# A change to a kernel

A Trainium2 kernel in Tile. Each change is traced through the code before it is run; then its result is given, and at the end why.

## The inputs

From the reference program:

~~~python
D_MODEL = 1024
BATCH = 1
SEQ = 512
DEPTH = 1
EPS = 1e-6
CONV_CH = D_MODEL
CONV_K = 31
CONV_PAD = (CONV_K - 1) // 2
ATTN_HEADS = 8
ATTN_DH = 64
ATTN_QK = ATTN_HEADS * 2 * ATTN_DH
ATTN_V = ATTN_HEADS * 2 * ATTN_DH
Q_BLOCK = 128
SGU_WIDTH = D_MODEL
SGU_GROUPS = 8
SGU_GROUP_DIM = SGU_WIDTH // SGU_GROUPS
CHUNK = 128
N_BRANCH = 3
D_FF = 4 * D_MODEL
COL_SIZES = (CONV_CH, CONV_CH, ATTN_QK, ATTN_QK, ATTN_V, SGU_WIDTH, SGU_WIDTH, N_BRANCH * D_MODEL)
SPLITS = tuple(int(s) for s in np.cumsum(COL_SIZES)[:-1])
W_IN_COLS = int(sum(COL_SIZES))
kernel_name = "hybrid_conv_diffattn_sgu_encoder"
_first_inputs = setup_inputs
_narrow_inputs = setup_inputs
~~~

The reference program's inputs, by name, type and shape:

~~~text
x: float32 [1, 512, 1024]
norm_mix_pre: float32 [1, 1024]
norm_mix_post: float32 [1, 1024]
w_in: float32 [1, 1024, 10240]
b_gate: float32 [1, 3072]
conv_w: float32 [1, 31, 1024]
conv_b: float32 [1, 1024]
conv_ln_g: float32 [1, 1024]
conv_ln_b: float32 [1, 1024]
lam_q1: float32 [1, 64]
lam_k1: float32 [1, 64]
lam_q2: float32 [1, 64]
lam_k2: float32 [1, 64]
subln_g: float32 [1, 128]
sgu_ln_g: float32 [1, 1024]
sgu_ln_b: float32 [1, 1024]
sgu_w: float32 [1, 8, 128, 128]
sgu_b: float32 [1, 8, 128]
w_proj_conv: float32 [1, 1024, 1024]
w_proj_attn: float32 [1, 1024, 1024]
w_proj_sgu: float32 [1, 1024, 1024]
w_out: float32 [1, 1024, 1024]
norm_ffn_pre: float32 [1, 1024]
norm_ffn_post: float32 [1, 1024]
w_ffn_up: float32 [1, 1024, 4096]
w_ffn_down: float32 [1, 4096, 1024]
~~~

## The kernel

This version passes the check below.

~~~python
from contextlib import ExitStack
import concourse.bass as bass
import concourse.tile as tile
from concourse import mybir
from concourse.masks import make_identity
from concourse._compat import with_exitstack
F32 = mybir.dt.float32
F32R = mybir.dt.float32r
AF = mybir.ActivationFunctionType
ALU = mybir.AluOpType
AX = mybir.AxisListType
PSUM = bass.MemoryType.PSUM
DRAM = bass.MemoryType.DRAM
P = 128
S = 512
D = 1024
KT = D // P
TT = S // P
H = 8
DFF = 4096
FT = DFF // P
CK = 31
PAD = 15
EPS = 1e-6
LAM_INIT = 0.2
SCALE = 64 ** -0.5
BIG = 2.0 ** 64
LATE = {1: [2], 3: [3], 5: [4], 6: [5], 7: [6, 7]}
AHEAD = 5
CONVG = 11
NORM = 1
TURN = {(2, 2): 0, (3, 2): 1, 1: 2, 2: 3}
W0AT = 1
LOWP = 3000
SHIFT = 112
ZA, ZB, QO, KO, VO, SU, SV, GL = 0, 1024, 2048, 3072, 4096, 5120, 6144, 7168
@with_exitstack
def encoder_layer(ctx: ExitStack, tc: tile.TileContext, a: dict, out: bass.AP):
    nc = tc.nc
    vec, act, pool = nc.vector, nc.scalar, nc.gpsimd
    class pe:
        @staticmethod
        def matmul(*args, **kw):
            return tc.keep_in_program_order(nc.tensor.matmul(*args, **kw))
        @staticmethod
        def transpose(*args, **kw):
            return tc.keep_in_program_order(nc.tensor.transpose(*args, **kw))
    def mk(name, bufs=1, **kw):
        return tc.tile_pool(name=name, bufs=bufs, reuse_waits="tile", **kw)
    def f32(ap):
        return ap.bitcast(F32)
    def split_psum(hi, lo, ps):
        act.activation(hi, ps, AF.Copy)
        return vec.tensor_tensor(lo, ps, f32(hi), op=ALU.subtract)
    x = a["x"]
    wv = {n: a[n].rearrange("(kt p) c -> p kt c", p=P)
          for n in ("w_in", "w_proj_conv", "w_proj_attn", "w_proj_sgu", "w_out", "w_ffn_up", "w_ffn_down")}
    def cols(n, c0):
        return wv[n][:, :, c0:c0 + P]
    def rows(n, k0, c0):
        return wv[n][:, k0:k0 + 2, c0:c0 + 512]
    def rows4(n, k0, c0):
        return wv[n][:, k0:k0 + 4, c0:c0 + 256]
    specs = []
    late = {h: [] for h in range(H)}
    late.update(LATE)
    GLU_LATE = sum(len(l) for l in late.values())
    for c in range(KT - GLU_LATE):
        specs += [cols("w_in", ZB + c * P), cols("w_in", ZA + c * P)]
    def spec_v(pr):
        return [rows4("w_in", k, VO + pr * 256) for k in (0, 4)]
    def spec_qk(h):
        return [cols("w_in", QO + h * P), cols("w_in", KO + h * P)]
    specs += spec_v(0) + spec_qk(0)
    for h in range(H):
        if h + 1 < H:
            specs += spec_qk(h + 1)
        if h % 2 == 0 and h + 2 < H:
            specs += spec_v(h // 2 + 1)
        for c in late[h]:
            specs += [cols("w_in", ZB + c * P), cols("w_in", ZA + c * P)]
    for nh in range(2):
        specs += [rows("w_in", k, SV + nh * 512) for k in range(0, KT, 2)]
    for n in range(KT):
        specs += [cols("w_proj_attn", n * P), cols("w_in", GL + D + n * P)]
    for g in range(KT):
        specs += [cols("w_in", SU + g * P)]
    for n in range(KT):
        specs += [cols("w_proj_sgu", n * P), cols("w_in", GL + 2 * D + n * P)]
    EARLY = 6
    specs += [cols("w_in", GL + n * P) for n in range(EARLY)]
    for n in range(KT):
        specs += [cols("w_in", GL + n * P)] if n >= EARLY else []
        specs += [cols("w_proj_conv", n * P)]
    xp = {"pool": None, "set": range(len(specs) + 4, len(specs) + 9)}
    for nh in range(2):
        specs += [rows("w_out", k, nh * 512) for k in range(0, KT, 2)]
    PLAIN = 4
    for n in range(PLAIN):
        specs += [cols("w_ffn_up", n * P)]
    def pad(stack, name, n):
        stack.enter_context(mk(name)).tile([P, n // 4], F32, tag=name, name=name)
    pad(ctx, "pad0", 384)
    wp = ctx.enter_context(mk("wp"))
    loaded = []
    taken = [0]
    def load_to(n):
        while len(loaded) < min(n, len(specs)):
            if len(loaded) in xp["set"] and xp["pool"] is None:
                break
            src = specs[len(loaded)]
            m = src.shape[2]
            raw = wp.tile([P, 1024], F32, tag="raw", bufs=3, name="w_raw")
            p, n_ = (xp["pool"], 5) if len(loaded) in xp["set"] else (wp, 3)
            hi = p.tile([P, 1024], F32R, tag="hi", bufs=n_, name="w_hi")
            lo = p.tile([P, 1024], F32R, tag="lo", bufs=n_, name="w_lo")
            nc.sync.dma_start(raw.rearrange("p (k c) -> p k c", c=m), src)
            act.activation(hi, raw, AF.Copy)
            vec.tensor_tensor(lo, raw, f32(hi[:, :]), op=ALU.subtract)
            loaded.append((hi.rearrange("p (k c) -> p k c", c=m), lo.rearrange("p (k c) -> p k c", c=m)))
    def take(m=1, ahead=2):
        i = taken[0]
        taken[0] += m
        load_to(i + m + ahead)
        return loaded[i:i + m]
    cp = ctx.enter_context(mk("cp"))
    pad(ctx, "pad1", 448)
    hp = ctx.enter_context(mk("hp"))
    ps = {"pool": None, "a": 4, "b": 4}
    def banks(stack, na):
        ps.update(pool=stack.enter_context(mk(f"ps{na}", space=PSUM)), a=na, b=8 - na)
    def bank(tag):
        return ps["pool"].tile([P, 512], F32, tag=tag, bufs=ps[tag], name=f"ps_{tag}")
    ph = ExitStack()
    banks(ph, 4)
    ident = cp.tile([P, P], F32, tag="ident", name="ident")
    make_identity(nc, ident)
    eps_t = cp.tile([P, 1], F32, tag="eps", name="eps_t")
    pool.memset(eps_t, EPS)
    big = ExitStack()
    cq = big.enter_context(mk("cq"))
    eps_s = cq.tile([P, 1], F32, tag="epss", name="eps_s")
    pool.memset(eps_s, EPS * 2.0 ** -40)
    def bcast(p, tag, src, n):
        t = p.tile([P, n], F32, tag=tag, name=tag)
        pool.dma_start(t, src.partition_broadcast(P))
        return t
    def eps_with(p, ss, scale):
        e = p.tile([P, 1], F32, tag="rs_e", bufs=4, name="rs_e")
        vec.tensor_scalar(e, ss, scale, EPS, op0=ALU.mult, op1=ALU.add)
        return e
    def rstd_of(p, ss, scale, eps=EPS, eps_tile=None, n=1, steps=1):
        v = p.tile([P, n], F32, tag=f"rs_v{n}", bufs=4 if n == 1 else 1, name="rs_v")
        vec.tensor_scalar(v, ss, scale, eps, op0=ALU.mult, op1=ALU.add)
        s = p.tile([P, n], F32, tag=f"rs_s{n}", bufs=4 if n == 1 else 1, name="rs_s")
        act.activation(s, ss, AF.Sqrt, bias=eps_t if eps_tile is None else eps_tile, scale=scale)
        r = p.tile([P, n], F32, tag=f"rs_r{n}", bufs=4 if n == 1 else 1, name="rs_r")
        vec.reciprocal(r, s)
        for _ in range(steps):
            if n == 1:
                vec.scalar_tensor_tensor(s, v, r, r, op0=ALU.mult, op1=ALU.mult)
            else:
                vec.tensor_tensor(s, v, r, op=ALU.mult)
                vec.tensor_tensor(s, s, r, op=ALU.mult)
            vec.tensor_scalar(s, s, -0.5, 1.5, op0=ALU.mult, op1=ALU.add)
            vec.tensor_tensor(r, r, s, op=ALU.mult)
        return r
    def to_T(src, hi, lo, tt):
        for half in range(2):
            b = bank("b")
            for j in range(4):
                kt = half * 4 + j
                pe.transpose(b[:, j * P:(j + 1) * P], src[:, kt * P:(kt + 1) * P], ident)
            b3 = b.rearrange("p (k t) -> p k t", t=P)
            c = slice(half * 4, half * 4 + 4)
            tk = slice(tt * P, (tt + 1) * P)
            ev = act.activation(hi[:, c, tk], b3, AF.Copy)
            vec.tensor_tensor(lo[:, c, tk], b3, f32(hi[:, c, tk]), op=ALU.subtract)
        return ev.ins
    def mm3(o, s, m, first, last):
        pe.matmul(o, s[0], m[0], start=first, stop=False)
        pe.matmul(o, s[0], m[1], start=False, stop=False)
        pe.matmul(o, s[1], m[0], start=False, stop=last)
    def unit_gen(b, w, mov, tk=slice(0, S)):
        for kt in range(KT):
            mm3(b, [t[:, kt] for t in w], [t[:, kt, tk] for t in mov], kt == 0, kt == KT - 1)
            yield
    def run(g):
        for _ in g:
            pass
    def unit(b, w, mov):
        run(unit_gen(b, w, mov))
    def held(name, tag, dt, at=(0, 16)):
        return [hp.tile([P, KT // 2 * S + n], dt, tag=tag + h_, name=name)[:, o:o + KT // 2 * S]
                for h_, n, o in zip("ab", (112, 16), at)]
    class KOf:
        def __init__(self, two):
            self.two = [t.rearrange("p (k s) -> p k s", s=S) for t in two]
        def __getitem__(self, at):
            k = at[1]
            if isinstance(k, slice):
                j = k.start // (KT // 2)
                k = slice(k.start - j * (KT // 2), k.stop - j * (KT // 2))
            else:
                j, k = divmod(k, KT // 2)
            return self.two[j][(at[0], k) + tuple(at[2:])]
    hh = KOf(held("hh", "hh", F32R))
    hl = KOf(held("hl", "hl", F32R))
    with mk("p0") as p0:
        gpre = p0.tile([P, D], F32, tag="gpre", name="gpre")
        act.dma_start(gpre, a["norm_mix_pre"].partition_broadcast(P))
        warm = p0.tile([P, 1], F32, tag="warm", name="warm")
        act.activation(warm, eps_t, AF.Sqrt)
        zero = p0.tile([P, S], F32R, tag="zero", name="zero")
        vec.memset(f32(zero[:, :]), 0.0)
        def keep_warm(n):
            b = bank("b")
            for _ in range(n):
                pe.matmul(b, zero[:, 0:P], zero, start=True, stop=True)
        keep_warm(26)
        xt = []
        for t in range(TT):
            xx = p0.tile([P, D], F32, tag="xx", bufs=4, name="xx")
            nc.sync.dma_start(xx, x[t * P:(t + 1) * P, :])
            xt.append(xx)
            if t == W0AT:
                load_to(1)
        evac = {}
        def norm_x(t):
            sq = p0.tile([P, D], F32, tag="sq", bufs=2, name="sq")
            ss = p0.tile([P, 1], F32, tag="ss", bufs=4, name="ss")
            i = act.activation(sq, xt[t], AF.Square, accum_out=ss)
            if t > 1:
                tc.add_manual_dep(i.ins, evac[t - 2].name, mybir.DependencyInfo(
                    mybir.DependencyClass.NoSync, mybir.DependencyReason.DATA), reason="order")
            r = rstd_of(p0, ss, 1.0 / D)
            hs = p0.tile([P, D], F32, tag="hs", bufs=2, name="hs")
            vec.scalar_tensor_tensor(hs, xt[t], r, gpre, op0=ALU.mult, op1=ALU.mult)
            evac[t] = to_T(hs, hh, hl, t)
        hT = (hh, hl)
        norm_x(0)
        keep_warm(3)
        norm_x(1)
        keep_warm(2)
        first = take(3, 0)
        fb = [bank("a") for _ in first]
        for n, w in enumerate(first):
            if n == 0:
                for i, (sw, m) in enumerate(((0, 0), (1, 0), (0, 1))):
                    for kt in range(KT):
                        pe.matmul(fb[0][:, 0:256], w[sw][:, kt], hT[m][:, kt, 0:256], start=i + kt == 0,
                                  stop=(i, kt) == (2, KT - 1))
            else:
                run(unit_gen(fb[n][:, 0:256], w, hT, slice(0, 256)))
            if n < 2:
                norm_x(2 + n)
        for n, w in enumerate(first):
            run(unit_gen(fb[n][:, 256:512], w, hT, slice(256, 512)))
        rowsrc = [("conv_b", 8), ("conv_ln_g", 8), ("conv_ln_b", 8), ("b_gate", 24), ("subln_g", 1), ("sgu_b", 8)]
        prow = p0.tile([P, P], F32, tag="prow", name="prow")
        pool.memset(prow, 0.0)
        off, col = 0, {}
        for n, k in rowsrc:
            pool.dma_start(prow[off:off + k, :], a[n].rearrange("(r c) -> r c", c=P) if len(a[n].shape) == 1 else a[n])
            col[n] = off
            off += k
        cw = p0.tile([32, D], F32, tag="cw", name="cw")
        pool.memset(cw, 0.0)
        pool.dma_start(cw[0:CK, :], a["conv_w"])
        pcol = cq.tile([P, P], F32, tag="pcol", name="pcol")
        b = bank("b")
        pe.transpose(b[:, 0:P], prow, ident)
        for c in range(KT):
            pe.transpose(b[:, P + c * 32:P + (c + 1) * 32], cw[:, c * P:(c + 1) * P], ident[0:32, 0:32])
        vec.tensor_copy(pcol, b[:, 0:P])
        convw = cq.tile([P, KT, 32], F32, tag="convw", name="convw")
        vec.tensor_copy(convw, b[:, P:P + KT * 32].rearrange("p (k j) -> p k j", j=32))
        def pc(n, i=0):
            return pcol[:, col[n] + i:col[n] + i + 1]
        sub08 = cq.tile([P, 1], F32, tag="sub08", name="sub08")
        vec.tensor_scalar(sub08, pc("subln_g"), 1.0 - LAM_INIT, None, op0=ALU.mult)
    pad(big, "pad2", 160)
    cvp = big.enter_context(mk("cvp"))
    apad = cvp.tile([P, KT, S + 2 * PAD], F32, tag="apad", name="apad")
    pool.memset(apad[:, :, 0:PAD], 0.0)
    pool.memset(apad[:, :, PAD + S:], 0.0)
    pad(big, "pad3", 64)
    mixp = big.enter_context(mk("mixp"))
    def conv_taps():
        for c in range(KT):
            acc = cvp.tile([P, S], F32, tag="acc", name="acc")
            vec.tensor_scalar(acc, apad[:, c, CK - 1:CK - 1 + S], convw[:, c, CK - 1:CK], pc("conv_b", c),
                              op0=ALU.mult, op1=ALU.add)
            yield
            for j in range(CK - 2, -1, -1):
                o = acc if j else apad[:, c, 0:S]
                vec.scalar_tensor_tensor(o, apad[:, c, j:j + S], convw[:, c, j:j + 1], acc,
                                         op0=ALU.mult, op1=ALU.add)
                yield
    taps = conv_taps()
    def conv(n, behind):
        with tc.issue_after(behind.ins):
            keep = tc.cur_priority
            tc.cur_priority = keep + LOWP
            for _ in range(n):
                next(taps, None)
            tc.cur_priority = keep + (tc.cur_priority - keep - LOWP)
    att = ExitStack()
    ap_ = att.enter_context(mk("att"))
    def glu_gate(bb, p):
        sg = p.tile([P, S], F32, tag="e", bufs=4, name="sg")
        act.activation(sg, bb, AF.Sigmoid)
        return sg
    def glu_out(c, ba, sg):
        conv(CONVG, vec.tensor_tensor(apad[:, c, PAD:PAD + S], ba, sg, op=ALU.mult))
    def glu(c, p):
        wb, wa = take(2)
        bb = bank("a")
        yield from unit_gen(bb, wb, hT)
        sg = glu_gate(bb, p)
        ba = bank("a")
        yield from unit_gen(ba, wa, hT)
        glu_out(c, ba, sg)
    glu_out(0, fb[1], glu_gate(fb[0], ap_))
    sg1 = glu_gate(fb[2], ap_)
    (w,) = take(1)
    b = bank("a")
    unit(b, w, hT)
    glu_out(1, b, sg1)
    for c in range(2, KT - GLU_LATE):
        run(glu(c, ap_))
    lam2 = []
    for i in (1, 2):
        lq = bcast(ap_, f"lq{i}", a[f"lam_q{i}"], 64)
        lk = bcast(ap_, f"lk{i}", a[f"lam_k{i}"], 64)
        pr = ap_.tile([P, 64], F32, tag="lpr", name="lpr")
        sm = cq.tile([P, 1], F32, tag=f"lsm{i}", name="lsm")
        vec.tensor_tensor(pr, lq, lk, op=ALU.mult)
        vec.reduce_sum(sm, pr, axis=AX.X)
        e = cq.tile([P, 1], F32, tag=f"le{i}", name="le")
        act.activation(e, sm, AF.Exp)
        lam2.append(e)
    nlam = cq.tile([P, 1], F32, tag="nlam", name="nlam")
    vec.tensor_tensor(nlam, lam2[1], lam2[0], op=ALU.subtract)
    vec.tensor_scalar(nlam, nlam, -LAM_INIT, None, op0=ALU.add)
    dist = ap_.tile([P, 896], F32, tag="dist", bufs=2, name="dist")
    pool.iota(dist, [[-1, 896]], base=384, channel_multiplier=1, allow_small_or_imprecise_dtypes=True)
    al = ap_.tile([P, 896], F32, tag="dist", bufs=2, name="al")
    vec.scalar_tensor_tensor(al, dist, -1.0, dist, op0=ALU.mult, op1=ALU.max)
    ob = mixp.tile([P, TT, H, P], F32, tag="mix", name="ob")
    oss = cq.tile([P, TT, H], F32, tag="oss", name="oss")
    ph.close()
    ph = ExitStack()
    banks(ph, 4)
    def proj_qk(h, got):
        wq, wk = take(2)
        bq = bank("a")
        yield from unit_gen(bq, wq, hT)
        qh = ap_.tile([P, 2, S], F32R, tag="qh", bufs=2, name="qh")
        ql = ap_.tile([P, 2, S], F32R, tag="ql", bufs=2, name="ql")
        for j, (s0, s1) in enumerate(((0, 64), (64, 0))):
            src = bq[s0:s0 + 64, :]
            hi, lo = qh[s0:s0 + 64, j], ql[s0:s0 + 64, j]
            act.activation(hi, src, AF.Copy, scale=-SCALE)
            vec.scalar_tensor_tensor(lo, src, -SCALE, f32(hi), op0=ALU.mult, op1=ALU.subtract)
            nc.sync.dma_start(f32(qh[s1:s1 + 64, j]), f32(qh[s0:s0 + 64, j]))
            nc.sync.dma_start(f32(ql[s1:s1 + 64, j]), f32(ql[s0:s0 + 64, j]))
        bk = bank("a")
        yield from unit_gen(bk, wk, hT)
        kk = ap_.tile([P, 2, S], F32R, tag="kk", bufs=2, name="kk")
        for j, (s0, s1) in enumerate(((0, 64), (64, 0))):
            src = bk[s0:s0 + 64, :]
            act.activation(kk[s0:s0 + 64, j], src, AF.Copy)
            vec.tensor_tensor(kk[s1:s1 + 64, j], src, f32(kk[s0:s0 + 64, j]), op=ALU.subtract)
        got["qk", h] = qh, ql, kk
    def proj_v(pr, got):
        w0, w1 = take(2)
        vh = ap_.tile([P, TT, 256], F32R, tag="vh", bufs=2, name="vh")
        vl = ap_.tile([P, TT, 256], F32R, tag="vl", bufs=2, name="vl")
        for t in range(TT):
            b = bank("a")
            tk = slice(t * P, (t + 1) * P)
            for kt in range(KT):
                mm3(b[:, 0:256], (hh[:, kt, tk], hl[:, kt, tk]), [w[:, kt % 4] for w in (w0, w1)[kt // 4]],
                    kt == 0, kt == KT - 1)
                if kt % 2:
                    yield
            split_psum(vh[:, t], vl[:, t], b[:, 0:256])
        got["v", pr] = vh, vl
    state = {"al": al}
    def head(h, got):
        qh, ql, kk = got["qk", h]
        nal = ap_.tile([P, 896], F32, tag="dist", bufs=2, name="al")
        act.activation(nal, state["al"], AF.Copy, scale=0.5)
        state["al"] = nal
        ath = ap_.tile([P, TT, S], F32R, tag="ath", bufs=1, name="ath")
        atl = ap_.tile([P, TT, S], F32R, tag="atl", bufs=1, name="atl")
        ats = {}
        def scores(q):
            tk = slice(q * P, (q + 1) * P)
            ex = []
            for j in range(2):
                b = bank("b")
                pe.matmul(b, qh[:, j, tk], kk[:, j], start=True, stop=False)
                pe.matmul(b, ql[:, j, tk], kk[:, j], start=False, stop=True)
                m = ap_.tile([P, 1], F32, tag="m", bufs=6, name="m")
                vec.tensor_tensor_reduce(b, b, nal[:, 384 - q * P:896 - q * P], 1.0, 3.0e38,
                                         ALU.add, ALU.min, m)
                e = ap_.tile([P, S], F32, tag="e", bufs=4, name="e")
                l = ap_.tile([P, 1], F32, tag="l", bufs=6, name="l")
                act.activation(e, b, AF.Exp, bias=m, scale=-1.0, accum_out=l)
                r = ap_.tile([P, 1], F32, tag="r", bufs=6, name="r")
                vec.reciprocal(r, l)
                ex.append((e, r))
            c1 = ap_.tile([P, 1], F32, tag="c1", bufs=4, name="c1")
            vec.tensor_tensor(c1, ex[1][1], nlam, op=ALU.mult)
            at = ap_.tile([P, S], F32, tag="at", bufs=4, name="at")
            act.activation(at, ex[0][0], AF.Copy, scale=ex[0][1])
            vec.scalar_tensor_tensor(at, ex[1][0], c1, at, op0=ALU.mult, op1=ALU.add)
            ats[q] = at
        def turn(q):
            tk = slice(q * P, (q + 1) * P)
            b = bank("b")
            for kt in range(TT):
                pe.transpose(b[:, kt * P:(kt + 1) * P], ats[q][:, kt * P:(kt + 1) * P], ident)
            split_psum(ath[:, :, tk], atl[:, :, tk], b.rearrange("p (k t) -> p k t", t=P))
        for step, q in ((scores, 0), (scores, 1), (scores, 2), (scores, 3), (turn, 0), (turn, 1), (turn, 2),
                        (turn, 3)):
            step(q)
            yield
        vh, vl = got["v", h // 2]
        b = bank("b")
        hc = slice((h % 2) * P, (h % 2 + 1) * P)
        for kt in range(TT):
            mm3(b, (vh[:, kt, hc], vl[:, kt, hc]), (ath[:, kt], atl[:, kt]), kt == 0, kt == TT - 1)
        oT = ap_.tile([P, S], F32, tag="oT", bufs=2, name="oT")
        act.activation(oT, b, AF.Copy)
        yield
        b = bank("b")
        for q in range(TT):
            pe.transpose(b[:, q * P:(q + 1) * P], oT[:, q * P:(q + 1) * P], ident)
        junk = ap_.tile([P, P], F32, tag="junk", bufs=2, name="junk")
        vec.tensor_scalar(ob[:, :, h, :], b.rearrange("p (k t) -> p k t", t=P), BIG, -BIG, op0=ALU.min, op1=ALU.max)
        for q in range(TT):
            act.activation(junk, ob[:, q, h], AF.Square, scale=2.0 ** -20, accum_out=oss[:, q, h:h + 1])
    def chain(*gens):
        for g in gens:
            yield from g
    got = {}
    run(proj_v(0, got))
    run(proj_qk(0, got))
    fills, quota = [], []
    for h in range(H):
        n = 0
        if h + 1 < H:
            fills.append(proj_qk(h + 1, got))
            n += 2 * KT
        if h % 2 == 0 and h + 2 < H:
            fills.append(proj_v(h // 2 + 1, got))
            n += 2 * KT
        for c in late[h]:
            fills.append(glu(c, ap_))
            n += 2 * KT
        quota.append(n)
    fill = chain(*fills)
    STEPS = 9
    def go(n):
        for _ in range(n):
            next(fill, None)
    go(AHEAD)
    for h in range(H):
        done = 0
        for i, _ in enumerate(head(h, got)):
            go((i + 1) * quota[h] // STEPS - done)
            done = (i + 1) * quota[h] // STEPS
    run(fill)
    sv_first = take(4)
    att.close()
    ph.close()
    ph = ExitStack()
    banks(ph, 4)
    brp = big.enter_context(mk("brp"))
    sgs = ExitStack()
    sp = sgs.enter_context(mk("sgu"))
    sg_g = bcast(sp, "sg_g", a["sgu_ln_g"], D)
    sg_b = bcast(sp, "sg_b", a["sgu_ln_b"], D)
    gv = [sp.tile([P, D], F32, tag="gv", bufs=4, name="gv") for _ in range(TT)]
    def sv_half(nh, ws, tag):
        bs = [bank(tag) for _ in range(TT)]
        for i, w in enumerate(ws):
            for t in range(TT):
                tk = slice(t * P, (t + 1) * P)
                for k in range(2):
                    kt = 2 * i + k
                    mm3(bs[t], (hh[:, kt, tk], hl[:, kt, tk]), [x_[:, k] for x_ in w], kt == 0, kt == KT - 1)
                yield
        for t in range(TT):
            act.activation(gv[t][:, nh * 512:(nh + 1) * 512], bs[t], AF.Gelu)
    run(sv_half(0, sv_first, "a"))
    oss2 = oss.rearrange("p t h -> p (t h)")
    orr = rstd_of(cq, oss2, 1.0 / P, EPS * 2.0 ** -40, eps_s, TT * H, 2)
    fin = cq.tile([P, TT * H], F32, tag="fin", name="fin")
    vec.tensor_scalar(fin, oss2, 2.0 ** 88, 2.0 ** -20, op0=ALU.is_lt, op1=ALU.mult)
    vec.tensor_tensor(orr, orr, fin, op=ALU.mult)
    bh = brp.tile([P, KT, S], F32R, tag="bh", name="bh")
    bl = brp.tile([P, KT, S], F32R, tag="bl", name="bl")
    fill = sv_half(1, take(4), "b")
    for h in range(H):
        next(fill)
        next(fill)
        b = bank("a")
        for q in range(TT):
            vec.tensor_scalar(ob[:, q, h], ob[:, q, h], orr[:, q * H + h:q * H + h + 1], None, op0=ALU.mult)
            pe.transpose(b[:, q * P:(q + 1) * P], ob[:, q, h], ident)
        act.activation(bh[:, h], b, AF.Copy, scale=sub08)
        vec.scalar_tensor_tensor(bl[:, h], b, sub08, f32(bh[:, h]), op0=ALU.mult, op1=ALU.subtract)
    run(fill)
    gvh = sp.tile([P, TT, D], F32R, tag="gvh", name="gvh")
    gvl = sp.tile([P, TT, D], F32R, tag="gvl", name="gvl")
    def ln_stats(p, parts):
        st = p.tile([P, 2, 6], F32, tag="st", bufs=4, name="st")
        for i, s in enumerate(parts):
            vec.bn_stats(st[:, i], s)
        mv = p.tile([P, 2], F32, tag="mv", bufs=4, name="mv")
        vec.bn_aggr(mv, st)
        r = rstd_of(p, mv[:, 1:2], 1.0)
        nb = p.tile([P, 1], F32, tag="nb", bufs=4, name="nb")
        vec.scalar_tensor_tensor(nb, mv[:, 0:1], -1.0, r, op0=ALU.mult, op1=ALU.mult)
        return mv, r, nb
    def gv_norm(t):
        mv, r, nb = ln_stats(sp, [gv[t][:, 0:512], gv[t][:, 512:1024]])
        act.activation(gv[t], gv[t], AF.Identity, bias=nb, scale=r)
        vec.tensor_tensor(gv[t], gv[t], sg_g, op=ALU.mult)
        vec.tensor_tensor(gv[t], gv[t], sg_b, op=ALU.add)
        act.activation(gvh[:, t], gv[t], AF.Copy)
        vec.tensor_tensor(gvl[:, t], gv[t], f32(gvh[:, t]), op=ALU.subtract)
    mix = mixp.tile([P, KT, S], F32, tag="mix", name="mix")
    def gate(p, wg, bri, n, tag="g", bufs=3):
        bg = bank("a")
        unit(bg, wg, hT)
        g = p.tile([P, S], F32, tag=tag, bufs=bufs, name="g")
        act.activation(g, bg, AF.Sigmoid, bias=pc("b_gate", bri * KT + n))
        return g
    def merge(p, name, mov, bri, first=False, last=None, hook=None, early=()):
        for n in range(KT):
            if n < len(early):
                (wpj,), g = take(1), early[n]
            else:
                if name == "w_proj_conv":
                    wg, wpj = take(2)
                else:
                    wpj, wg = take(2)
                g = gate(p, wg, bri, n)
            bp = bank("a")
            unit(bp, wpj, mov)
            if first:
                done = vec.tensor_tensor(mix[:, n], bp, g, op=ALU.mult)
            else:
                vec.tensor_tensor(g, bp, g, op=ALU.mult)
                done = vec.tensor_tensor(mix[:, n], mix[:, n], g, op=ALU.add)
            if hook:
                hook(n, done)
            if last:
                act.activation(last[0][:, n], mix[:, n], AF.Copy)
                vec.tensor_tensor(last[1][:, n], mix[:, n], f32(last[0][:, n]), op=ALU.subtract)
    ws_t = {}
    def beside_attn(n, i):
        if n < TT:
            gv_norm(n)
            conv(5, i)
        else:
            conv(14, i)
        if n == TT:
            wraw = sp.tile([P, D], F32, tag="gv", bufs=4, name="wraw")
            pool.dma_start(wraw.rearrange("p (g s) -> p g s", s=P), a["sgu_w"].rearrange("g t s -> t g s"))
            ws_t["raw"] = wraw
        if n == 6:
            turn_ws()
    def turn_ws():
        wraw = ws_t["raw"]
        wsh = sp.tile([P, KT, P], F32R, tag="gv", bufs=4, name="wsh")
        wsl = sp.tile([P, KT, P], F32R, tag="gv", bufs=4, name="wsl")
        for half in range(2):
            b = bank("b")
            for j in range(4):
                g = half * 4 + j
                pe.transpose(b[:, j * P:(j + 1) * P], wraw[:, g * P:(g + 1) * P], ident)
            split_psum(wsh[:, half * 4:half * 4 + 4], wsl[:, half * 4:half * 4 + 4],
                       b.rearrange("p (k t) -> p k t", t=P))
        ws_t["s"] = wsh, wsl
    merge(sp, "w_proj_attn", (bh, bl), 1, first=True, hook=beside_attn)
    wsh, wsl = ws_t["s"]
    sh = brp.tile([P, KT, S], F32R, tag="bh", name="sh")
    sl = brp.tile([P, KT, S], F32R, tag="bl", name="sl")
    for g in range(KT):
        (w,) = take(1)
        gc = slice(g * P, (g + 1) * P)
        b = bank("b")
        mm3(b, (wsh[:, g], wsl[:, g]), (gvh[:, :, gc], gvl[:, :, gc]), True, True)
        mx = sp.tile([P, S], F32, tag="g", bufs=3, name="mx")
        act.activation(mx, b, AF.Identity, bias=pc("sgu_b", g))
        bu = bank("a")
        unit(bu, w, hT)
        gu = sp.tile([P, S], F32, tag="g", bufs=3, name="gu")
        act.activation(gu, bu, AF.Gelu)
        b2 = bank("b")
        for n in range(TT):
            pe.transpose(b2[:, n * P:(n + 1) * P], mx[:, n * P:(n + 1) * P], ident)
        vec.tensor_tensor(gu, b2, gu, op=ALU.mult)
        act.activation(sh[:, g], gu, AF.Copy)
        conv(3, vec.tensor_tensor(sl[:, g], gu, f32(sh[:, g]), op=ALU.subtract))
    sgs.close()
    c3 = ExitStack()
    p3 = c3.enter_context(mk("p3"))
    ch = p3.tile([P, KT, S], F32R, tag="ch", name="ch")
    cl = p3.tile([P, KT, S], F32R, tag="cl", name="cl")
    ys = []
    def conv_norm(t):
        bs = [bank("b") for _ in range(2)]
        for c in range(KT):
            pe.transpose(bs[c // 4][:, (c % 4) * P:(c % 4 + 1) * P], apad[:, c, t * P:(t + 1) * P], ident)
        mv, r, nb = ln_stats(p3, bs)
        y = p3.tile([P, D], F32, tag="y", bufs=4, name="y")
        for i in range(2):
            act.activation(y[:, i * 512:(i + 1) * 512], bs[i], AF.Identity, bias=nb, scale=r)
        ys.append(y)
    def conv_silu(c):
        b = bank("b")
        for t in range(TT):
            pe.transpose(b[:, t * P:(t + 1) * P], ys[t][:, c * P:(c + 1) * P], ident)
        f = p3.tile([P, S], F32, tag="g", bufs=3, name="f")
        act.activation(f, b, AF.Silu, bias=pc("conv_ln_b", c), scale=pc("conv_ln_g", c))
        act.activation(ch[:, c], f, AF.Copy)
        vec.tensor_tensor(cl[:, c], f, f32(ch[:, c]), op=ALU.subtract)
    merge(p3, "w_proj_sgu", (sh, sl), 2, hook=lambda n, i: conv(9 if n < KT - 1 else KT * CK, i))
    ga = []
    for n in range(EARLY):
        (wg,) = take(1)
        ga.append(gate(p3, wg, 0, n, "ga", EARLY))
        if NORM <= n < NORM + 2:
            conv_norm(2 * (n - NORM))
            conv_norm(2 * (n - NORM) + 1)
        elif NORM + 2 <= n < NORM + 4:
            for c in range(4 * (n - NORM) - 8, 4 * (n - NORM) - 4):
                conv_silu(c)
    mh = brp.tile([P, KT, S], F32R, tag="bh", name="mh")
    ml = brp.tile([P, KT, S], F32R, tag="bl", name="ml")
    merge(p3, "w_proj_conv", (ch, cl), 0, last=(mh, ml), early=ga)
    c3.close()
    dp = ctx.enter_context(mk("dp", space=DRAM))
    x1d = dp.tile([S, D], F32, name="x1d")
    h2h = KOf(held("h2h", "hh", F32R, (SHIFT, 0)))
    h2l = KOf(held("h2l", "hl", F32R, (SHIFT, 0)))
    with mk("p4") as p4:
        xp["pool"] = p4
        gpost = bcast(p4, "gpost", a["norm_mix_post"], D)
        gpre2 = bcast(p4, "gpre2", a["norm_ffn_pre"], D)
        xr = mixp.tile([P, TT, D], F32, tag="mix", name="xr")
        pool.dma_start(xr, x.rearrange("(t p) c -> p t c", p=P))
        wk = cvp.tile([P, TT, D], F32, tag="apad", name="wk")
        ws = take(4)
        b0 = [bank("a") for _ in range(TT)]
        b1 = [bank("b") for _ in range(TT)]
        def out_mm(bs, t, i, w):
            tk = slice(t * P, (t + 1) * P)
            for k in range(2):
                kt = 2 * i + k
                mm3(bs[t], (mh[:, kt, tk], ml[:, kt, tk]), [x_[:, k] for x_ in w], kt == 0, kt == KT - 1)
        for i, w in enumerate(ws):
            for t in range(TT):
                out_mm(b0, t, i, w)
        ws = take(4)
        h2s = []
        for t in range(TT):
            for i in range(4):
                out_mm(b1, t, i, ws[i])
                if (t, i) in TURN:
                    to_T(h2s[TURN[t, i]], h2h, h2l, TURN[t, i])
            ss = p4.tile([P, 2], F32, tag="ss", bufs=4, name="ss")
            u, jk = wk[:, t], p4.tile([P, D], F32, tag="jk", bufs=3, name="jk")
            act.activation(jk[:, 0:512], b0[t], AF.Square, accum_out=ss[:, 0:1])
            e = eps_with(p4, ss[:, 0:1], 1.0 / D)
            act.activation(jk[:, 512:], b1[t], AF.Square, accum_out=ss[:, 1:2])
            r = rstd_of(p4, ss[:, 1:2], 1.0 / D, e, e)
            for i, bs in enumerate((b0, b1)):
                hf = slice(i * 512, (i + 1) * 512)
                vec.tensor_tensor(u[:, hf], bs[t], gpost[:, hf], op=ALU.mult)
            vec.scalar_tensor_tensor(u, u, r, xr[:, t], op0=ALU.mult, op1=ALU.add)
            nc.sync.dma_start(x1d[t * P:(t + 1) * P, :], u)
            s2 = p4.tile([P, 1], F32, tag="s2", bufs=4, name="s2")
            act.activation(jk, u, AF.Square, accum_out=s2)
            r2 = rstd_of(p4, s2, 1.0 / D)
            vec.scalar_tensor_tensor(jk, u, r2, gpre2, op0=ALU.mult, op1=ALU.mult)
            h2s.append(jk)
        early = take(4)
        eb = [bank("a") for _ in early]
        h2 = (h2h, h2l)
        for n, w in enumerate(early):
            run(unit_gen(eb[n][:, 0:256], w, h2, slice(0, 256)))
            if n in TURN:
                to_T(h2s[TURN[n]], h2h, h2l, TURN[n])
    big.close()
    fp = ctx.enter_context(mk("fp"))
    gpo = bcast(fp, "gpo", a["norm_ffn_post"], D)
    f = fp.tile([P, FT, S], F32, tag="f", name="f")
    blocks = {}
    def load_block(q, name):
        if q < FT // 4:
            i, j = int(name[0]) - 1, int(name[1]) - 1
            p, tag, n_ = (wp, "raw", 3) if name == "12" else (fp, "aq", 6)
            t = p.tile([P, 1024], F32, tag=tag, bufs=n_, name="w_raw")
            nc.sync.dma_start(t.rearrange("p (k c) -> p k c", c=256),
                              rows4("w_ffn_up", 4 * j, q * 512 + i * 256))
            blocks[q, name] = t
    def snap(src, t=None):
        if t is None:
            t = fp.tile([P, S], F32, tag="sn", bufs=4, name="snap")
        order(act.activation(t, src, AF.Copy))
        return t
    for n in ("11", "21", "22", "12"):
        load_block(1, n)
    fp.tile([P, S], F32, tag="sn", bufs=4, name="snap")
    fp.tile([P, S], F32, tag="r", bufs=2, name="r")
    ring = fp.tile([P, 8 * 1024 + P], F32R, tag="ring", name="ring")
    pin = [True]
    def order(i):
        return tc.keep_in_program_order(i) if pin[0] else i
    def half(j, at):
        return ring[:, at + j * 1024:at + (j + 1) * 1024]
    def f_out(n, ts, src, sign):
        order(act.activation(src, src, AF.Relu, scale=sign))
        order(act.activation(f[:, n:n + 2, ts], src.rearrange("p (x t) -> p x t", x=2), AF.Square))
    def plain(n):
        b = eb[n]
        run(unit_gen(b[:, 256:512], early[n], h2, slice(256, 512)))
    def plain_out(n):
        r = fp.tile([P, S], F32, tag="r", bufs=2, name="r")
        order(act.activation(r, eb[n], AF.Relu))
        order(act.activation(f[:, n], r, AF.Square))
    t1, t2 = slice(0, 256), slice(256, 512)
    def quarter(j, ts):
        return [t[:, 4 * j:4 * j + 4, ts] for t in h2]
    sums = []
    for i in range(8):
        sums.append(f[:, 16 + 2 * i:18 + 2 * i].rearrange("p n s -> p (n s)"))
    def q4(t):
        return t.rearrange("p (k s) -> p k s", s=256)
    B = {}
    for i, (j, k) in enumerate(((0, 0), (0, 1), (1, 1), (1, 0))):
        h_, l_ = quarter(j, (t1, t2)[k])
        B[j, k] = sums[i]
    T = {}
    def block(j, k):
        h_, l_ = quarter(j, (t1, t2)[k])
        order(vec.tensor_tensor(q4(B[j, k]), f32(h_), f32(l_), op=ALU.add))
    def side(i):
        if i in (0, 3):
            m, n = ((0, 0), (0, 1)) if i == 0 else ((1, 1), (0, 1))
            order(vec.tensor_tensor(sums[4 + i], B[m], B[n], op=ALU.subtract))
        else:
            order(vec.scalar_tensor_tensor(sums[4 + i], sums[3 + i], -1.0, B[1, 2 - i], op0=ALU.mult,
                                           op1=ALU.subtract))
    def side_hi(i):
        T[i] = q4(half(2 * i, SHIFT)), q4(half(2 * i + 1, SHIFT))
        order(act.activation(half(2 * i, SHIFT), sums[4 + i], AF.Copy))
    def side_lo(i):
        order(vec.tensor_tensor(half(2 * i + 1, SHIFT), sums[4 + i], f32(half(2 * i, SHIFT)), op=ALU.subtract))
    def w_sum(q, i):
        g = lambda n: blocks[q, n]
        if i == 2:
            blocks[q, "x"] = wp.tile([P, 1024], F32, tag="raw", bufs=3, name="w_sum")
            order(vec.tensor_tensor(g("x"), g("21"), g("22"), op=ALU.add))
        elif i in (3, 4):
            order(vec.tensor_tensor(g("x"), g("x"), g("11" if i == 3 else "12"), op=ALU.add))
        elif i == 6:
            order(vec.tensor_tensor(g("21"), g("21"), g("11"), op=ALU.add))
    def w_hi(q, i):
        hi = wp.tile([P, 1024], F32R, tag="hi", bufs=3, name="w_hi")
        lo = wp.tile([P, 1024], F32R, tag="lo", bufs=3, name="w_lo")
        blocks[q, i] = hi, lo, blocks[q, ("11", "12", "x", "x", "x", "22", "21")[i]]
        order(act.activation(hi, blocks[q, i][2], AF.Copy))
    def w_lo(q, i):
        hi, lo, raw = blocks[q, i]
        order(vec.tensor_tensor(lo, raw, f32(hi[:, :]), op=ALU.subtract))
        blocks[q, i] = [t.rearrange("p (k c) -> p k c", c=256) for t in (hi, lo)]
    def operand(q, i):
        w_sum(q, i)
        w_hi(q, i)
        w_lo(q, i)
    def product(o, q, i, m, first):
        w = blocks.pop((q, i))
        for kt in range(4):
            for x_ in range(2):
                xc, oc = slice(x_ * P, (x_ + 1) * P), slice(x_ * 256, (x_ + 1) * 256)
                for p_, (sw, sm) in enumerate(((0, 0), (0, 1), (1, 0))):
                    pe.matmul(o[:, oc], w[sw][:, kt, xc], m[sm][:, kt], start=first and kt + x_ + p_ == 0,
                              stop=kt == 3 and p_ == 2, skip_group_check=True)
    def plus(ps_, t):
        r = fp.tile([P, S], F32, tag="r", bufs=2, name="r")
        order(vec.tensor_tensor(r, ps_, t, op=ALU.add))
        return r
    ORDER = ("p1", "p5", "p6", "p2", "p7", "p4", "p3")
    seq = [("p1", i) for i in range(4)] + [(1, 0), (1, 1)]
    units = iter(range(2, 8))
    for p_ in ("p5", "p6", "p2", "p7"):
        for i in range(4):
            seq.append((p_, i))
            if i % 2 and p_ != "p2":
                seq.append((1, next(units)))
    units = iter(range(5))
    for p_ in ("p4", "p3"):
        for i in range(4):
            seq.append((p_, i))
            if i % 2:
                seq.append((2, next(units)))
    seq += [(2, 4), (2, 5), (2, 6), (2, 7)]
    A_OF = {"p1": (1, 1), "p2": (1, 2), "p3": (1, 2), "p4": (2, 2), "p5": (2, 1), "p6": (2, 1), "p7": (1, 1)}
    B_OF = {"p1": [], "p2": [(2, 1)], "p3": [(2, 2)], "p4": [(2, 1)], "p5": [], "p6": [], "p7": []}
    def fa(j, k, p_):
        n0 = 8 * (k - 1) + 4 * p_
        return f[:, n0:n0 + 4, (j - 1) * 256:j * 256]
    def w_raws(step):
        p_, i = step
        if p_ in B_OF:
            return [rows("w_ffn_down", 8 * (k - 1) + 2 * i, (n - 1) * 512) for k, n in B_OF[p_]]
        return [rows("w_ffn_down", 16 + 2 * i, (p_ - 1) * 512)]
    todo = [r for st in seq for r in w_raws(st)]
    raws = []
    def top_up():
        while todo and len(raws) < 3:
            t = wp.tile([P, 1024], F32, tag="raw", bufs=3, name="w_raw")
            nc.sync.dma_start(t.rearrange("p (k c) -> p k c", c=512), todo.pop(0))
            raws.append(t)
    sums2 = {}
    def sum_at(n, i):
        return sums2[n, i // 2][:, (i % 2) * 1024:(i % 2 + 1) * 1024]
    def load_sum(n, i):
        if i % 2 == 0:
            sums2[n, i // 2] = hp.tile([P, KT // 2 * S + (16 if i else 112)], F32,
                                       tag=("hh" if n == "t1" else "hl") + "ab"[i // 2], name=n)
        nc.sync.dma_start(sum_at(n, i).rearrange("p (k c) -> p k c", c=512),
                          rows("w_ffn_down", *((2 * i, 0) if n == "t1" else (8 + 2 * i, 512))))
    def add_sum(n, i):
        pool.dma_start(sum_at(n, i).rearrange("p (k c) -> p k c", c=512), rows("w_ffn_down", 2 * i, 512),
                       accum_op=ALU.add)
    fparts, wparts = {}, {}
    plain_f = []
    def f_prep(step):
        p_, i = step
        if p_ in A_OF:
            if i % 2:
                return
            h_ = i // 2
            if p_ == "p5":
                vec.tensor_tensor(fa(1, 1, h_), fa(2, 1, h_), fa(1, 1, h_), op=ALU.subtract)
                vec.tensor_tensor(fa(2, 1, h_), fa(2, 1, h_), fa(2, 2, h_), op=ALU.subtract)
            elif p_ == "p6":
                vec.tensor_tensor(fa(2, 1, h_), fa(2, 2, h_), fa(1, 1, h_), op=ALU.subtract)
            elif p_ == "p3":
                vec.tensor_tensor(fa(1, 2, h_), fa(1, 2, h_), fa(2, 1, h_), op=ALU.subtract)
            n = 2 * ORDER.index(p_) + h_
            hi, lo = [q4(half(2 * (n % 4) + x_, 0)) for x_ in range(2)]
            src = fa(*A_OF[p_], h_)
        else:
            if (p_, i) in ((2, 5), (2, 6)):
                hi, lo = [half(2 * (i - 3) + x_, 0) for x_ in range(2)]
            else:
                n = 2 * (((p_ - 1) * 8 + i) % 2)
                hi, lo = plain_f[n:n + 2]
            hi, lo = [t.rearrange("p (k s) -> p k s", s=S) for t in (hi, lo)]
            src = f[:, 16 + 2 * i:18 + 2 * i]
        act.activation(hi, src, AF.Copy)
        vec.tensor_tensor(lo, src, f32(hi), op=ALU.subtract)
        fparts[step if p_ not in A_OF else (p_, i // 2, "f")] = hi, lo
    def w_prep(step):
        p_, i = step
        top_up()
        mine = [raws.pop(0) for _ in w_raws(step)]
        if p_ in ("p1", "p5", "p6", "p4"):
            src = sum_at("t1", i)
            if p_ in ("p6", "p4"):
                vec.tensor_tensor(src, src, mine[0] if mine else sum_at("t3", i), op=ALU.add)
        else:
            src = sum_at("t3", i) if p_ == "p7" else mine[0]
        hi = wp.tile([P, 1024], F32R, tag="hi", bufs=3, name="w_hi")
        lo = wp.tile([P, 1024], F32R, tag="lo", bufs=3, name="w_lo")
        act.activation(hi, src, AF.Copy)
        vec.tensor_tensor(lo, src, f32(hi), op=ALU.subtract)
        wparts[step] = [t.rearrange("p (k c) -> p k c", c=512) for t in (hi, lo)]
        top_up()
    def prep(n):
        if n == 0:
            f_prep(seq[0])
        if n + 1 < len(seq):
            f_prep(seq[n + 1])
        if n < len(seq):
            w_prep(seq[n])
        if n < len(seq) and seq[n][0] in ("p1", "p6"):
            add_sum("t1" if seq[n][0] == "p1" else "t3", seq[n][1])
    block(0, 0)
    block(0, 1)
    side(0)
    block(1, 1)
    side(1)
    block(1, 0)
    plain(0)
    plain_out(0)
    side_hi(0)
    side_lo(0)
    plain(1)
    w_hi(1, 0)
    plain_out(1)
    w_lo(1, 0)
    side(2)
    plain(2)
    w_hi(1, 1)
    plain_out(2)
    side_hi(1)
    w_lo(1, 1)
    w_sum(1, 2)
    side_lo(1)
    plain(3)
    w_hi(1, 2)
    plain_out(3)
    w_lo(1, 2)
    w_sum(1, 3)
    def first(i):
        if i == 0:
            w_hi(1, 3)
            w_lo(1, 3)
            side_hi(2)
            w_sum(1, 4)
        elif i == 1:
            w_hi(1, 4)
        elif i == 2:
            side_lo(2)
            w_lo(1, 4)
            side(3)
            w_hi(1, 5)
            w_lo(1, 5)
            w_sum(1, 6)
            side_hi(3)
            side_lo(3)
        elif i == 3:
            w_hi(1, 6)
        elif i == 4:
            w_lo(1, 6)
            pin[0] = False
    for q in range(1, FT // 4):
        c1, c2 = 4 * q, 4 * q + 2
        def ahead(i):
            if i + 2 < 7:
                if q > 1:
                    operand(q, i + 2)
            elif q + 1 < FT // 4:
                operand(q + 1, i + 2 - 7)
            else:
                prep(i - 5)
        def behind(i):
            if q == 1:
                first(i)
        ahead(0)
        ba = bank("a")
        product(ba, q, 0, quarter(0, t1), True)
        if q == FT // 4 - 1:
            for i in range(2):
                load_sum("t1", i)
        s1 = snap(ba)
        behind(0)
        ahead(1)
        bd = bank("b")
        product(bd, q, 1, quarter(1, t1), True)
        behind(1)
        f_out(c1, t1, plus(bd, s1), 1.0)
        ahead(2)
        load_block(q + 1, "11")
        load_block(q + 1, "21")
        be = bank("a")
        product(be, q, 2, T[0], True)
        se = snap(be)
        behind(2)
        ahead(3)
        product(ba, q, 3, T[1], False)
        sv = snap(ba)
        behind(3)
        load_block(q + 1, "22")
        load_block(q + 1, "12")
        ahead(4)
        product(be, q, 4, quarter(1, t2), False)
        if q == FT // 4 - 1:
            for n, i in (("t1", 2), ("t1", 3), ("t3", 0), ("t3", 1), ("t3", 2), ("t3", 3)):
                if i == 0:
                    top_up()
                load_sum(n, i)
            plain_f += [fp.tile([P, 1024], F32R, tag="aq", bufs=6, name="f_part") for _ in range(4)]
        f_out(c1, t2, plus(be, sv), 1.0)
        behind(4)
        ahead(5)
        bc = bank("b")
        product(bc, q, 5, T[2], True)
        sc = snap(bc)
        ahead(6)
        product(ba, q, 6, T[3], False)
        f_out(c2, t1, plus(ba, sc), -1.0)
        f_out(c2, t2, plus(ba, se), -1.0)
    ss = cp.tile([P, TT, 2], F32, tag="fss", name="fss")
    es = []
    bd = [bank("a") for _ in range(2)]
    be = [bank("b") for _ in range(2)]
    ba = [bank("a") for _ in range(2)]
    bc = [bank("b") for _ in range(2)]
    BANKS = {"p1": bd, "p2": bd, "p5": be, "p3": be, "p6": ba, "p7": ba, "p4": bc, 1: bd + bc, 2: be + ba}
    begun = set()
    def mm(step, t):
        p_, i = step
        w = wparts[step]
        b = BANKS[p_][t]
        key = (id(b), p_ == 2)
        start = (p_ == 2 and t > 1 and key not in begun) or not any(k[0] == id(b) for k in begun)
        begun.add(key)
        for k in range(2):
            if p_ in A_OF:
                m = [x_[:, 2 * (i % 2) + k, t * P:(t + 1) * P] for x_ in fparts[p_, i // 2, "f"]]
            else:
                m = [x_[:, k, t * P:(t + 1) * P] for x_ in fparts[step]]
            for c_, (sf, sw) in enumerate(((0, 0), (0, 1), (1, 0))):
                pe.matmul(b, m[sf], w[sw][:, k], start=start and k + c_ == 0, stop=k == 1 and c_ == 2,
                          skip_group_check=True)
    fix = {}
    def finish(nh, t, xs=None):
        hf = slice(nh * 512, (nh + 1) * 512)
        src = BANKS[nh + 1][t]
        jk = fp.tile([P, S], F32, tag="r", bufs=2, name="jk")
        if (nh, t) in fix:
            k_, op = fix[nh, t]
            vec.tensor_tensor(jk, src, k_, op=op)
            src, jk = jk, k_
        act.activation(jk, src, AF.Square, accum_out=ss[:, t, nh:nh + 1])
        vec.tensor_tensor(us[t // 2][:, t % 2, hf], src, gpo[:, hf], op=ALU.mult)
        if nh == 0:
            es.append(eps_with(cp, ss[:, t, 0:1], 1.0 / D))
            return
        r = rstd_of(cp, ss[:, t, 1:2], 1.0 / D, es[t], es[t])
        for e, i in ((nc.sync, 0), (act, 1)):
            hf = slice(i * 512, (i + 1) * 512)
            vec.scalar_tensor_tensor(us[t // 2][:, t % 2, hf], us[t // 2][:, t % 2, hf], r, xs[t // 2][:, t % 2, hf], op0=ALU.mult, op1=ALU.add)
            e.dma_start(out[t * P:(t + 1) * P, hf], us[t // 2][:, t % 2, hf])
    TAIL = 3
    s1 = e_ = v6 = w7 = None
    for n, step in enumerate(seq[:-TAIL]):
        late = step in (("p1", 3), ("p5", 3), ("p6", 3), ("p7", 3))
        if not late:
            prep(n + 2)
        p_, i = step
        for t in ((2, 3, 0, 1) if p_ == 1 else range(TT) if p_ == 2 else range(2)):
            mm(step, t)
        if step == ("p1", 3):
            s1 = [snap(b) for b in bd]
        elif step == ("p5", 3):
            e_ = [snap(b) for b in be]
        elif step == ("p6", 3):
            v6 = fp.tile([P, 2, S], F32, tag="aq", bufs=6, name="v6")
            for t in range(2):
                snap(ba[t], v6[:, t])
                vec.tensor_tensor(v6[:, t], v6[:, t], s1[t], op=ALU.subtract)
                fix[1, t] = v6[:, t], ALU.add
        elif step == ("p7", 3):
            w7 = fp.tile([P, 2, S], F32, tag="aq", bufs=6, name="w7")
            for t in range(2):
                snap(ba[t], w7[:, t])
                vec.tensor_tensor(w7[:, t], w7[:, t], s1[t], op=ALU.subtract)
                fix[0, 2 + t] = w7[:, t], ALU.subtract
                vec.tensor_tensor(e_[t], e_[t], w7[:, t], op=ALU.add)
                fix[1, 2 + t] = e_[t], ALU.add
        elif step == (1, 7):
            us = [t.rearrange("p (t c) -> p t c", c=D) for t in held("us", "hl", F32)]
            for t in range(2):
                finish(0, t)
        elif step == ("p4", 3):
            xs = [t.rearrange("p (t c) -> p t c", c=D) for t in held("xs", "hh", F32)]
            for h_, t in enumerate(xs):
                pool.dma_start(t, x1d[h_ * 256:(h_ + 1) * 256, :].rearrange("(t p) c -> p t c", p=P))
            for t in range(2, TT):
                finish(0, t)
        if late:
            prep(n + 2)
    prep(len(seq) - 1)
    for t in range(TT):
        for step in seq[-TAIL:]:
            mm(step, t)
        finish(1, t, xs)
    ph.close()
_INS = ["x", "norm_mix_pre", "norm_mix_post", "w_in", "b_gate", "conv_w", "conv_b", "conv_ln_g", "conv_ln_b",
        "lam_q1", "lam_k1", "lam_q2", "lam_k2", "subln_g", "sgu_ln_g", "sgu_ln_b", "sgu_w", "sgu_b",
        "w_proj_conv", "w_proj_attn", "w_proj_sgu", "w_out", "norm_ffn_pre", "norm_ffn_post",
        "w_ffn_up", "w_ffn_down"]
def build(arrays):
    import concourse.bacc as _bacc
    nc = _bacc.Bacc("TRN2", target_bir_lowering=False, num_devices=1)
    args = {}
    for n in _INS:
        a = arrays[f"in_{n}_dram"]
        args[n] = nc.dram_tensor(f"in_{n}_dram", a.shape, mybir.dt.from_np(a.dtype), kind="ExternalInput").ap()
    out = nc.dram_tensor("out_0_dram", (S, D), F32, kind="ExternalOutput").ap()
    with tile.TileContext(nc) as tc:
        encoder_layer(tc, args, out)
    return nc
def kernel(**inputs):
    import numpy as np
    from concourse.bass_utils import run_bass_kernel_spmd
    arrays = {f"in_{n}_dram": np.ascontiguousarray(np.asarray(inputs[n])[0]) for n in _INS}
    nc = build(arrays)
    r = run_bass_kernel_spmd(nc, [arrays], core_ids=[0])
    return r.results[0]["out_0_dram"].reshape(1, S, D)
~~~

## The check

Each version is built for the chip and then run in the instruction-level simulator with its race detector on. The run must end, and the outputs must be finite and agree with the reference within bounds. A version can fail by a data race, a semaphore race, a deadlock, NaN or inf, wrong values, a read of memory that it has not written, or a refusal by the build. The simulator fills memory that was never written with NaN and refuses most reads of bytes that still belong to an earlier tile. Tile gives a tile its slot at its first write; tiles of one tag take their slots in the order in which the code first writes them, while other ready work may be reordered; a deadlock over slots is found when the kernel is built.

## Change 1, to the kernel above

~~~diff
--- before.py
+++ after.py
@@ -286,17 +286,21 @@
     pool.memset(apad[:, :, PAD + S:], 0.0)
     pad(big, "pad3", 64)
     mixp = big.enter_context(mk("mixp"))
+    POOLED = (1, 3, 5, 7)
+    def tile_taps(c, eng, tag):
+        acc = cvp.tile([P, S], F32, tag=tag, name="acc")
+        eng.tensor_scalar(acc, apad[:, c, CK - 1:CK - 1 + S], convw[:, c, CK - 1:CK], pc("conv_b", c),
+                          op0=ALU.mult, op1=ALU.add)
+        yield
+        for j in range(CK - 2, -1, -1):
+            o = acc if j else apad[:, c, 0:S]
+            eng.scalar_tensor_tensor(o, apad[:, c, j:j + S], convw[:, c, j:j + 1], acc,
+                                     op0=ALU.mult, op1=ALU.add)
+            yield
     def conv_taps():
         for c in range(KT):
-            acc = cvp.tile([P, S], F32, tag="acc", name="acc")
-            vec.tensor_scalar(acc, apad[:, c, CK - 1:CK - 1 + S], convw[:, c, CK - 1:CK], pc("conv_b", c),
-                              op0=ALU.mult, op1=ALU.add)
-            yield
-            for j in range(CK - 2, -1, -1):
-                o = acc if j else apad[:, c, 0:S]
-                vec.scalar_tensor_tensor(o, apad[:, c, j:j + S], convw[:, c, j:j + 1], acc,
-                                         op0=ALU.mult, op1=ALU.add)
-                yield
+            if c not in POOLED:
+                yield from tile_taps(c, vec, "acc")
     taps = conv_taps()
     def conv(n, behind):
         with tc.issue_after(behind.ins):
@@ -312,7 +316,10 @@
         act.activation(sg, bb, AF.Sigmoid)
         return sg
     def glu_out(c, ba, sg):
-        conv(CONVG, vec.tensor_tensor(apad[:, c, PAD:PAD + S], ba, sg, op=ALU.mult))
+        i = vec.tensor_tensor(apad[:, c, PAD:PAD + S], ba, sg, op=ALU.mult)
+        if c in POOLED:
+            run(tile_taps(c, pool, "pacc"))
+        conv(CONVG, i)
     def glu(c, p):
         wb, wa = take(2)
         bb = bank("a")
@@ -620,10 +627,11 @@
         for c in range(KT):
             pe.transpose(bs[c // 4][:, (c % 4) * P:(c % 4 + 1) * P], apad[:, c, t * P:(t + 1) * P], ident)
         mv, r, nb = ln_stats(p3, bs)
-        y = p3.tile([P, D], F32, tag="y", bufs=4, name="y")
+        if not ys:
+            ys.extend(brp.tile([P, TT, D], F32, tag="bh", name="y")[:, t_] for t_ in range(TT))
+        y = ys[t]
         for i in range(2):
             act.activation(y[:, i * 512:(i + 1) * 512], bs[i], AF.Identity, bias=nb, scale=r)
-        ys.append(y)
     def conv_silu(c):
         b = bank("b")
         for t in range(TT):
~~~

### Trace

1. The diff, in order.
 - Hunk 1 adds `POOLED = (1, 3, 5, 7)` and the generator `tile_taps(c, eng, tag)`. `conv_taps` now yields taps only for c = 0, 2, 4, 6. It touches `apad`, `convw`, `pcol` and `cvp` tag `"acc"`.
 - Hunk 2 changes `glu_out`: it keeps the instruction as `i`, runs `tile_taps(c, pool, "pacc")` for odd c (new `cvp` tag `"pacc"`, 2048 bytes), then calls `conv(CONVG, i)`.
 - Hunk 3 changes `conv_norm`: `p3` tag `"y"` with 4 slots goes. `ys` is filled once from a generator over `brp.tile([P, TT, D], F32, tag="bh", name="y")[:, t_]`.

2. Tap counts. The vector taps number 4 * 31 = 124. `next(taps, None)` tolerates exhaustion, and `conv(KT * CK, i)` at the last hook asks for 248. For c = 1 on Pool the first trip reads `apad[:, 1, 30:542]` and writes `acc`. A middle trip, j = 15, reads `apad[:, 1, 15:527]`. The last, j = 0, reads 0:512 and writes 0:512 at the same positions. No tap after j = 0 reads that channel, so the in-place result has the same form as before.

3. Is a tap missed or done before its gate value exists? `tile_taps` is called after `vec.tensor_tensor(apad[:, c, PAD:PAD + S], ba, sg, op=ALU.mult)` in the code, and Tile tracks that write to the read on Pool. For an even c, the sequence c = 0, 2, 4, 6 could run ahead of its `glu_out`. At `glu_out(0)` 11 taps go, at `glu_out(1)` 22 in all; 31 finish channel 0. `glu_out(2)` reaches 33, so channel 2 begins with 2 taps, issued after the write of channel 2.
 The late ones use `LATE = {1: [2], 3: [3], 5: [4], 6: [5], 7: [6, 7]}`, so `GLU_LATE` is 6 and channel 2 comes third. `glu_out(3)` gives 44, (4) 55, (5) 66 (channel 4 begins at 63), (6) 77, (7) 88. Channel 6 begins at 94, after all gates. Channel 4 was written before tap 63. No tap is early.

4. Are the new Pool operands legal? All tensors (`apad`, `acc`, `convw`, `pcol`) are SBUF, and the Trainium skill's PSUM page bars GpSimd only from PSUM. The multiply-accumulate form on Pool uses SBUF streams and `[P, 1]` scalars; for this particular instruction on Pool the Trainium skill does not say. No refusal is shown by the printed lines.

5. Consecutive Pool taps read `acc` written by the previous one. The Trainium skill's GPSIMD reference says Pool order is unsafe when a different core wrote the partitions read. Each tap keeps partition p to partition p, hence to the same core, and Tile also records the dependency on `acc`. For c = 3, the slot `"pacc"` has bufs 1 and waits for the release of the tile of c = 1, whose last reader is the j = 0 tap earlier on the same queue. That chain moves forward only.

6. Space. `"pacc"` adds 2048 bytes wherever `cvp` lives. Pools under all middle phases are common, so compare tops. The old `p3` phase holds `ch` 16384, `cl` 16384, `y` 16384, `g` 6144, `ga` 12288: 67584 plus small tiles. The `sgu` phase holds `sg_g`, `sg_b` 8192, `gv` 16384, `gvh`, `gvl` 32768, `g` 6144: 63488 plus small tiles, and with 2048 more 65536. That is under the 67584 that already fits. `p4` holds 8192 + 12288 + 40960 = 61440, also under it with 2048 more. The `att` phase has about 88000 but no `brp` (32768), so it is smaller. The new `p3` loses 16384. Space closes.

7. Hunk 3: how many tiles does `brp.tile([P, TT, D], F32, tag="bh", name="y")[:, t_] for t_ in range(TT)` create? The call stands in the element expression, so it is evaluated for each `t_`: 4 calls, 4 tiles of 16384 bytes. Entry t is row t of tile number t, not row t of one shared tile. The kernel's `gv = [sp.tile(...) for _ in range(TT)]` uses the same form to obtain four tiles, there with `bufs=4`.

8. How many slots has tag `"bh"`? `brp` comes from `mk("brp")`, whose default is `bufs=1`, and the new call gives no `bufs`. So one slot serves `bh`, `sh`, the four `y` tiles and `mh`.

9. The first `y` tile. `conv_norm(0)` writes `ys[0]` with `act.activation(y[:, i * 512:(i + 1) * 512], bs[i], ...)`. The slot held `sh`, last read by `merge(p3, "w_proj_sgu", (sh, sl), 2, ...)`, which precedes it. With `NORM = 1`, n = 1 runs `conv_norm(0)` and `conv_norm(1)`. The first tile gets the slot.

10. The second `y` tile. `conv_norm(1)` first writes `ys[1]`, which needs the slot back from `ys[0]`. The release of `ys[0]` depends on all its accessors. These include `pe.transpose(b[:, t * P:(t + 1) * P], ys[t][:, c * P:(c + 1) * P], ident)` with t = 0 in every `conv_silu(c)`, c = 0 to 7, at n = 3 and n = 4.

11. Can all eight reads of `ys[0]` run before `ys[1]` exists? `pe.transpose` goes through `tc.keep_in_program_order`. In `conv_silu(0)` the t = 0 transpose is followed by t = 1, which reads `ys[1]`. The t = 0 transposes of `conv_silu(1)` to `conv_silu(7)` stand behind it. So the release of `ys[0]` waits for the t = 1 transpose of c = 0; that waits for the write of `ys[1]`; that waits for the release of `ys[0]`. The cycle closes, and other ready work cannot break it.

12. Could the four share the slot because they touch different rows? A slot is given to a tile, sized to the whole tile, so row offsets do not make them share it. Had they shared, the rows would be disjoint; the code does not ask for that.

13. Weighing. Tap order, space and Pool dependencies close. The Pool instruction's legality is a small residual risk that would appear earlier. The slot cycle among four `"bh"` tiles with one slot holds on every schedule, and the build should find it while allocating slots. The forecast is a deadlock.

Verdict before the run: it deadlocks (chance of passing: 3 in 100).

### Result

The version was refused by the build.

~~~text
ValueError: I-530: Engine Pool is invalid for TensorScalarPtr instruction. Must be DVE. A scalar_tensor_tensor runs only on the Vector engine (DVE), and the compiler refuses the program. Use nc.vector.scalar_tensor_tensor
  line 336, in encoder_layer: glu_out(1, b, sg1)
  line 321, in glu_out: run(tile_taps(c, pool, "pacc"))
  line 189, in run: for _ in g:
  line 297, in tile_taps: eng.scalar_tensor_tensor(o, apad[:, c, j:j + S], convw[:, c, j:j + 1], acc,
~~~

## Trying a fix

The message names line 297, `eng.scalar_tensor_tensor(o, ...)`, reached from `glu_out(1, b, sg1)` through `run(tile_taps(c, pool, "pacc"))`. Channel 1 is in `POOLED`, so `eng` is `pool`, and that form runs only on the Vector engine. The generator had already passed `eng.tensor_scalar` with two `[P, 1]` scalars, so only the 30 later taps of each odd channel need another form. The change's `eng` argument set this off. A repair can keep the taps on Pool: a `tensor_scalar` product into a temporary, then a `tensor_tensor` add. A temporary in `ap_` serves, because every `glu_out` precedes `att.close()`. Steps 7 to 11 of the trace found a second fault, still hidden: four `"bh"` tiles for one slot. One `brp.tile` call outside the generator cures it.

~~~diff
--- before.py
+++ after.py
@@ -295,6 +295,11 @@
         for j in range(CK - 2, -1, -1):
             o = acc if j else apad[:, c, 0:S]
-            eng.scalar_tensor_tensor(o, apad[:, c, j:j + S], convw[:, c, j:j + 1], acc,
-                                     op0=ALU.mult, op1=ALU.add)
+            if eng is pool:
+                pt = ap_.tile([P, S], F32, tag="ptap", name="ptap")
+                eng.tensor_scalar(pt, apad[:, c, j:j + S], convw[:, c, j:j + 1], None, op0=ALU.mult)
+                eng.tensor_tensor(o, pt, acc, op=ALU.add)
+            else:
+                eng.scalar_tensor_tensor(o, apad[:, c, j:j + S], convw[:, c, j:j + 1], acc,
+                                         op0=ALU.mult, op1=ALU.add)
             yield
     def conv_taps():
@@ -629,5 +634,6 @@
         mv, r, nb = ln_stats(p3, bs)
         if not ys:
-            ys.extend(brp.tile([P, TT, D], F32, tag="bh", name="y")[:, t_] for t_ in range(TT))
+            y_all = brp.tile([P, TT, D], F32, tag="bh", name="y")
+            ys.extend(y_all[:, t_] for t_ in range(TT))
         y = ys[t]
         for i in range(2):
~~~

No `scalar_tensor_tensor` is left on Pool, and each product and add keeps partitions in place. The `att` phase grows by 2048 bytes for `"ptap"` beside the 2048 of `"pacc"`, yet has no `brp`, so it stays below the old `p3` top. The single `y` tile of 16384 bytes follows `sh` and is last read before `mh` is written. The remaining risk is a further Pool refusal or an address-dependent fault from the shifted pools. A pass is likely. Chance of passing: 84 in 100.

The patched version passed the check.

The pass confirms that Pool accepts the pair `tensor_scalar` and `tensor_tensor`, and that the version fits and gives right values. The patch cures the fault for the check and keeps the odd channels on Pool. It gives up the fused tap on the odd channels: each of their later taps is now two instructions and needs `"ptap"`. The single `y` tile was not run alone, so the deadlock it removes is not proven, and the patched version was not run on a chip.

## Why change 1 failed

The rule comes from the build's message: `scalar_tensor_tensor` belongs to the Vector engine alone, wherever its operands lie. Before the change each tap was issued through `vec`, and that engine name protected it.

The second fault has its own rule: each `tile()` call makes a tile, and tiles of one tag with one slot take turns, each waiting for the last use of the one before. No run reached it.

On a chip. The build refuses this version, so no program exists and nothing reaches a chip.

The trace in hindsight. Step 4 went wrong. It asked whether the Pool operands were legal, checked that they lie in SBUF, and passed on because "No refusal is shown by the printed lines". Legality per engine is a separate question from memory access. In the first kernel every `scalar_tensor_tensor` is issued through `vec`, while `pool` issues only `memset`, `iota` and `dma_start`. That is a hint and not the rule, but it was reason to doubt the new pairing.

Step 13 noted that such a refusal "would appear earlier" and still ranked it as small. The verdict named a deadlock; the version did fail, but by the refusal of an instruction.

Steps 7 to 11 name a second fault, and that reasoning follows from the code, but the build stopped before it, so no run showed it. The patched version calls `brp.tile` once and slices `y_all`. The counts in steps 2, 3 and 6 hold.

To carry over. When a change passes another engine into a helper, check each instruction the helper issues against what that engine accepts, apart from where its operands lie. Here `tensor_scalar` on Pool raised no refusal, and `scalar_tensor_tensor` was refused.
